# A change to a kernel

A Trainium2 kernel in raw Bass. Each change is traced through the code before it is run; then its result is given, and at the end why.

## The inputs

From the reference program:

~~~python
D_MODEL = 1024
BATCH = 1
SEQ = 256
DEPTH = 2
NORM_EPS = 1e-6
GLA_HEADS = 4
GLA_DV = D_MODEL // 8
GLA_DK = GLA_DV // 2
GLA_LOWRANK = 16
GLA_TAU = 16.0
GLA_CHUNK = 64
NSA_HEADS = 8
NSA_KV_GROUPS = 2
NSA_HEAD_DIM = D_MODEL // 16
CMP_BLOCK = 32
CMP_STRIDE = 16
CMP_HIDDEN = 4 * NSA_HEAD_DIM
SEL_BLOCK = 64
N_SELECT = 8
WINDOW = 512
Q_BLOCK = 128
D_INNER = 2 * D_MODEL
SSM_HEAD_DIM = 64
SSM_HEADS = D_INNER // SSM_HEAD_DIM
SSM_GROUPS = 4
SSM_STATE = 128
CONV_K = 4
SSM_CHUNK = 64
CONV_CH = D_INNER + 2 * SSM_GROUPS * SSM_STATE
FFN_DENSE = ((8 * D_MODEL // 3 + 127) // 128) * 128
N_EXPERTS = 8
TOP_K = 2
FFN_EXPERT = 7 * D_MODEL // 2
N_EVEN = (DEPTH + 1) // 2
N_ODD = DEPTH // 2
HYB_SPLITS = (GLA_HEADS * GLA_DK, GLA_HEADS * GLA_DK, GLA_HEADS * GLA_DV, GLA_LOWRANK, GLA_HEADS * GLA_DV,
              NSA_HEADS * NSA_HEAD_DIM, 6 * NSA_KV_GROUPS * NSA_HEAD_DIM, 3 * NSA_HEADS)
HYB_IN = sum(HYB_SPLITS)
SSM_SPLITS = (D_INNER, CONV_CH, SSM_HEADS)
def setup_inputs(seed=0):
    out = dict(first_inputs(seed))
    for name, value in second_inputs(seed + 1).items():
        if name != "x":
            out[name + "_2"] = value
    return out
def setup_inputs(seed=0):
    import zlib
    import numpy as np
    out = dict(_drawn_inputs(seed))
    spreads = {}
    factors = {'gla_gk_bias': 5.545,
     'nsa_cmp_pe': 5.256,
     'dense_mod_b': 2.887,
     'ssm_conv_b': 4.995,
     'ssm_d': 3.194,
     'moe_mod_b': 2.681,
     'gdn_norm_g_2': 8.0,
     'ffn_conv_b_2': 8.0}
    for name, (base, spread) in spreads.items():
        noise = np.random.default_rng([zlib.crc32(name.encode()), seed]).standard_normal(out[name].shape)
        drawn = base * np.exp(spread * noise) if base else spread * noise
        out[name] = __import__('jax').numpy.asarray(drawn.astype(out[name].dtype))
    for name, factor in factors.items():
        out[name] = (out[name] * factor).astype(out[name].dtype)
    return out
~~~

## The kernel

This version passes the check below. Parts that the changes do not touch are left out, as marked.

~~~python
import numpy as np
import concourse.bass as bass
from concourse import mybir
from concourse.alu_op_type import AluOpType as ALU
from contextlib import ExitStack, contextmanager
F32 = mybir.dt.float32
R32 = mybir.dt.float32r
AF = mybir.ActivationFunctionType
AX = mybir.AxisListType
D = 1024
T = 256
KC = 8
# ... lines 13 to 74 left out
    def __init__(self, book, sem, name, by=1):
        self.book, self.sem, self.name, self.by, self.n = book, sem, name, by, 0
    def up(self, event=None):
        self.n += self.by
        if event is not None:
            self.book.value[self.name, event] = self.n
        return self.sem, self.by
    def mark(self, event):
        self.book.value[self.name, event] = self.n
    def at(self, event):
        if self.book.counting:
            return self.sem, self.book.value.get((self.name, event), 1)
        return self.sem, self.book.value[self.name, event]
    def now(self):
        return self.sem, self.n
class Done:
    def then_inc(self, *sem):
        return self
DONE = Done()
NOTHING = (None, 0)
class Engine:
    def __init__(self, e):
        self.e, self.passed = e, {}
    def wait_ge(self, sem, n):
        if n > self.passed.get(sem, 0):
            self.passed[sem] = n
            if self.e:
                self.e.wait_ge(sem, n)
    def matmul(self, o, lhsT, rhs, start=True, stop=True, skip=False):
        return self.e.matmul(o, lhsT, rhs, start=start, stop=stop, skip_group_check=skip) if self.e else DONE
    def transpose(self, o, i, ident):
        n = i.shape[0]
        return self.e.transpose(o, i, ident[0:n, 0:n]) if self.e else DONE
    def activation(self, o, i, f, **kw):
        return self.e.activation(o, i, f, **kw) if self.e else DONE
    def table(self):
        return self.e.preload_act_table_set("natural_log_exp_and_others") if self.e else DONE
    def tensor_tensor(self, o, a, b, op):
        return self.e.tensor_tensor(o, a, b, op) if self.e else DONE
    def tensor_scalar(self, o, a, s1, op0, s2=None, op1=None):
        if not self.e:
            return DONE
# ... lines 117 to 122 stand in the diff
        return self.e.tensor_reduce(o, i, AX.X, op, negate=negate) if self.e else DONE
    def reciprocal(self, o, i):
        return self.e.reciprocal(o, i) if self.e else DONE
    def scan(self, o, a, b):
        return self.e.tensor_tensor_scan(o, a, b, 0.0, ALU.mult, ALU.add) if self.e else DONE
    def bn_stats(self, o, i):
        return self.e.bn_stats(o, i) if self.e else DONE
    def bn_aggr(self, o, i):
        return self.e.bn_aggr(o, i) if self.e else DONE
    def memset(self, o, v):
        return self.e.memset(o, v) if self.e else DONE
    def dma_start(self, o, i):
        return self.e.dma_start(o, i) if self.e else DONE
    def scatter_rows(self, o, rows, i):
        return self.e.indirect_dma_start(o, bass.IndirectOffsetOnAxis(ap=rows, axis=0), i, None) if self.e else DONE
    def gather_rows(self, o, i, rows):
        return self.e.indirect_dma_start(o, None, i, bass.IndirectOffsetOnAxis(ap=rows, axis=0)) if self.e else DONE
    def sem_inc(self, sem, n):
        return self.e.sem_inc(sem, n) if self.e else DONE
# ... lines 142 to 157 left out
    def __init__(self, i, t, was, signal=None, landed=NOTHING):
        self.i, self.t, self.was, self.landing, self.landed = i, t, was, signal, landed
# ... lines 160 to 164 left out
        self.now = [None] * len(self.tensors)
        self.next = 0
    def take(self, key, i=None):
        if i is None:
            i, self.next = self.next, (self.next + 1) % len(self.tensors)
        was = self.book.left.get((self.name, self.now[i]), NOTHING)
        assert self.book.counting or self.now[i] is None or was is not NOTHING, (self.now[i], key)
        self.now[i] = key
        self.book.place[self.name, key] = i
        return Place(i, self.tensors[i], was, self.landings[i] if self.landings else None)
    def of(self, key):
        i = self.book.place.get((self.name, key), 0) if self.book.counting else self.book.place[self.name, key]
        landed = self.landings[i].at(key) if self.landings else NOTHING
        return Place(i, self.tensors[i], NOTHING, None, landed)
    def leave(self, key, signal):
        self.book.left[self.name, key] = signal.now()
# ... lines 181 to 186 left out
    def take(self, key):
        i = self.numbers[self.k % len(self.numbers)]
        self.k += 1
        return self.ring.take(key, i)
# ... lines 191 to 209 left out
    def __init__(self, key, of, ks, cs, last, home=None, apart=0):
        self.apart = apart
        self.key, self.of, self.ks, self.cs, self.last, self.home = key, of, ks, cs, last, home
# ... lines 213 to 221 left out
def row_units(key, width, c0, per, last=True):
# ... lines 223 to 235 left out
class Units:
    def __init__(self, S, name, units, size, stack=None, slots=None, buffers=None, depth=NUNIT):
# ... lines 238 to 240 left out
        self.S, self.name, self.units = S, name, list(units)
# ... lines 242 to 260 left out
    def split_hi(self, e, n):
        u, S = self.units[n], self.S
# ... lines 263 to 266 left out
        e.activation(self.view(self.hi, n), u.raw(s.t), AF.Copy).then_inc(*S.a.up((self.name, "hi", n)))
    def low_signal(self, n):
        return self.S.g if n in self.on_gpsimd else self.S.v
    def split_lo(self, e, n):
        u, S = self.units[n], self.S
# ... lines 272 to 281 left out
    def columns(self, e, n, hT, hTl, o, c0=0, w=128, ready=None, idle=0):
        hi, lo = self.parts(e, n)
        idle_products(self.S.c, e, o[:, 0:128], idle)
        for k in range(KC):
            if ready:
                e.wait_ge(*ready(k))
# ... lines 288 to 303 left out
        self.gen, self.pace, self.calls, self.count, self.done = gen(self), (1, 1), 0, 0, set()
# ... lines 305 to 319 left out
class Kit:
    def __init__(self, nc, io, cn, out):
        self.nc, self.io, self.cn, self.out = nc, io, cn, out
# ... lines 323 to 326 left out
        psum = [self.ctx.enter_context(nc.psum_tensor(f"ps{i}", [128, 512], F32)) for i in range(8)]
        self.psum = self.ring("psum", psum)
        self.banks = self.pool(range(8))
        slots = self.sb("slots", [128, NSLOT, SLOT])
        self.slot = [slots[:, i, :] for i in range(NSLOT)]
        self.slots = self.ring("slots", self.slot, "weights")
        self.K = {}
# ... lines 334 to 336 left out
    def sb(self, name, shape, stack=None, dt=F32):
        return (self.ctx if stack is None else stack).enter_context(self.nc.sbuf_tensor(name, list(shape), dt))
# ... lines 339 to 344 left out
    def put(self, at, name, shape, dt=F32):
        with self.above(at) as stack:
            return self.sb(name, shape, stack, dt)
    def event_signal(self, name, by=1):
        s = Signal(self.book, self.ctx.enter_context(self.nc.semaphore(name)), name, by)
        self.signals.append(s)
        return s
# ... lines 352 to 360 left out
        self.K[name] = self.sb("k_" + (as_ or name), [128, self.cn[name].shape[1]], stack)
# ... lines 362 to 371 left out
    def load(self, e, key, src, of, pieces=None, slots=None):
# ... lines 373 to 386 left out
def norm_scalar(c, e, S, ready):
    e.wait_ge(*c.first.g.at("eps"))
    e.table()
    for h in range(2):
        e.wait_ge(*ready[h])
        e.activation(c.xn[:, h, :], c.X[:, h, :], AF.Square, accum_out=c.ssq[:, h:h + 1]).then_inc(*S.a.up())
        e.wait_ge(*S.a.now())
        e.activation(c.rst[:, h:h + 1], c.ssq[:, h:h + 1], AF.Ln, scale=1.0 / D, bias=c.eps[:, :]).then_inc(*S.a.up())
# ... lines 395 to 402 left out
def turn_tensor(c, e, S, src, ready, idle=(0, 0)):
    e.wait_ge(*c.ident_landed.at("ident"))
    for n in range(4):
        h, k0 = n // 2, n % 2 * 4
        ps = c.banks.take((S.name, "turned", n))
# ... lines 408 to 410 left out
        e.wait_ge(*ready[n * len(ready) // 4])
# ... lines 412 to 423 left out
def modulated_vector(c, e, S, name, hT, hTl, h):
    s1, s2 = c.s12[name]
    e.wait_ge(*columns_ready(c, name))
    e.wait_ge(*S.t.at(("turned", 2 * h)))
    for j in (4 * h, 4 * h + 1):
        n, i0, k, hs, x = modulated_piece(c, j)
        ps = c.psum.of((S.name, "turned", n))
        for i in range(2):
            e.tensor_scalar(x[:, i, :], ps.t[:, (i0 + i) * 128:(i0 + i + 1) * 128], s1[:, k + i:k + i + 1], ALU.mult, s2[:, k + i:k + i + 1], ALU.add).then_inc(*S.v.up(("modulated", j)))
# ... lines 433 to 438 left out
def modulated_scalar(c, e, S, name, hT, h, own_first=False):
    s1, s2 = c.s12[name]
    e.wait_ge(*columns_ready(c, name))
    def high(j):
        n, i0, k, hs, x = modulated_piece(c, j)
        e.wait_ge(*(S.v if n % 2 == 0 else S.a).at(("modulated", j)))
        e.activation(hT[:, k:k + 2, hs], x, AF.Copy).then_inc(*S.a.up(("HT", j)))
    for j in (4 * h + 2, 4 * h + 3):
# ... lines 447 to 449 left out
        ps = c.psum.of((S.name, "turned", n))
        e.wait_ge(*S.t.at(("turned", n)))
        for i in range(2):
            e.activation(x[:, i, :], ps.t[:, (i0 + i) * 128:(i0 + i + 1) * 128], AF.Identity, scale=s1[:, k + i:k + i + 1], bias=s2[:, k + i:k + i + 1]).then_inc(*S.a.up(("modulated", j)))
# ... lines 454 to 456 left out
def turned_scalar(c, e, S, hT):
    for n in range(4):
        h, k0 = n // 2, n % 2 * 4
        ps = c.psum.of((S.name, "turned", n))
        e.wait_ge(*S.t.at(("turned", n)))
        e.activation(hT[:, k0:k0 + 4, h * 128:(h + 1) * 128], ps.t[:, :].rearrange("p (a t) -> p a t", t=128), AF.Copy).then_inc(*S.a.up(("HT", n)))
# ... lines 463 to 466 left out
        ps = c.psum.of((S.name, "turned", n))
# ... lines 468 to 470 left out
def project_tensor(c, e, S, U, hi, lo, first, tiles, ready, banks=None, begin=None, after=None):
    count = len(tiles)
    o = {}
    def one(n, h):
        u_hi, u_lo = U.parts(e, first + n)
        hs = slice(h * 128, (h + 1) * 128)
        for f, g in enumerate(tiles[n]):
# ... lines 478 to 481 left out
            e.wait_ge(*ready(g))
            for i in range(2):
                cs = slice(i * 512, (i + 1) * 512)
# ... lines 485 to 488 left out
            for i in range(2):
                cs = slice(i * 512, (i + 1) * 512)
# ... lines 491 to 516 left out
def project_quarters(c, e, S, U, hi, lo, first, tiles, ready, banks=None, begin=None, after=None, hold=2):
    count = len(tiles)
    o = {}
    def one(n, h, i):
        u_hi, u_lo = U.parts(e, first + n)
        hs, cs = slice(h * 128, (h + 1) * 128), slice(i * 512, (i + 1) * 512)
        for f, g in enumerate(tiles[n]):
            start, end = n == 0 and f == 0, n == count - 1 and g == tiles[n][-1]
            e.wait_ge(*ready(g))
# ... lines 526 to 561 left out
def gated_vector(c, e, S, U, name, then):
    g = c.gates[GATE_SLOT[name]]
    c.side_v.until((name, "rows"))
    e.wait_ge(*c.side.v.at(("gate", name)))
    e.wait_ge(*S.t.at(("turned", 3)))
    for h in range(2):
        for i in range(2):
            cs = slice(i * 512, (i + 1) * 512)
# ... lines 570 to 573 left out
            e.tensor_tensor(c.xn[:, h, cs], ps.t[:, :], g[:, cs], ALU.mult).then_inc(*S.v.up())
            c.psum.leave((S.name, U.name, "sum", h, i), S.v)
            e.wait_ge(*S.v.now())
            e.tensor_tensor(c.X[:, h, cs], c.X[:, h, cs], c.xn[:, h, cs], ALU.add).then_inc(*S.v.up(("X", h)))
    S.v.mark("gated")
def first(c):
    io, K, X, xn = c.io, c.K, c.X, c.xn
    S = c.first = Stage(c, "first")
    for n in ("causal", "tie", "iota", "before", "ident"):
        c.const(n)
    ones = c.ones = c.sb("ones", [128, 128])
    parts = {
# ... lines 586 to 590 left out
        "m": [(n + "_mod_b", r128(io[n + "_mod_b"][0])) for n in ("hyb", "dense", "ssm", "moe")],
# ... lines 592 to 597 left out
                          (f"fconvb{l}", r128(io["ffn_conv_b_2"][l]))]
    parts["ln"] = [(f"ln{i}_{n}{l}", r128(io[f"ln{i}_{n}_2"][l])) for l in range(2) for i in (1, 2) for n in ("g", "b")]
    vec = c.vec = {}
    cols, count = {}, {}
    for block, ps in parts.items():
        count[block] = sum(s.shape[0] for _, s in ps)
        cols[block] = c.sb("v_" + block, [128, count[block]])
        at = 0
        for name, s in ps:
# ... lines 607 to 613 stand in the diff
    for i, n in enumerate(("hyb", "dense", "ssm", "moe")):
        s12[n] = [c.put(12 + i / 16 + j / 32, f"s{j + 1}_{n}", [128, KC]) for j in range(2)]
# ... lines 616 to 636 stand in the diff
        c.load(e, ("hyb_mod", 0), src(0, 0, 4), (4, D))
        c.load(e, ("hyb_mod", 1), src(0, 4, 4), (4, D))
        e.dma_start(X[:, :, :], io["x"][0].rearrange("(h p) d -> p h d", p=128)).then_inc(*x_landed.up("x"))
        c.load(e, ("hyb_mod", 2), src(1, 0, 4), (4, D))
        for (k, n), sig in zip(LATE, p3_landed):
            e.dma_start(p3[:, k:k + n, :], src(1, 4 + k, n)).then_inc(*sig.up("p3"))
        for n in ("causal", "tie", "iota", "before"):
            e.dma_start(K[n][:, :], c.cn[n]).then_inc(*const_landed.up("consts"))
    def rows_of(e, b):
        at = 0
        for _, s in parts[b]:
            e.dma_start(rows[b][at:at + s.shape[0], :], s).then_inc(*rows_landed[b].up("rows"))
            at += s.shape[0]
    def scalar(e):
        rows_of(e, "c")
# ... lines 652 to 658 stand in the diff
        n = count[b]
        e.wait_ge(*ps.was)
        e.wait_ge(*ident_landed.at("ident"))
        e.wait_ge(*rows_landed[b].at("rows"))
        e.transpose(ps.t[:, 0:n], rows[b][0:n, :], K["ident"]).then_inc(*S.t.up(("cols", b)))
    def turned(e, b):
        ps = c.psum.of(("cols", b))
# ... lines 666 to 698 stand in the diff
        e.tensor_scalar(sc_e[:, :], sc_e[:, :], 1.0, ALU.add).then_inc(*S.v.up())
        e.wait_ge(*S.v.now())
# ... lines 701 to 715 stand in the diff
                    x = p3[:, k - 4, :]
                else:
                    piece = ("hyb_mod", 2 * part + k // 4)
# ... lines 719 to 739 stand in the diff
    def jobs():
        for name, slot, third, which in SIDE:
# ... lines 742 to 748 stand in the diff
                free[2] = c.hyb.v.at("gated")
# ... lines 750 to 756 stand in the diff
            yield
            for n, (part, k) in enumerate(chunks):
                if n + 2 < len(chunks):
                    get(n + 2)
                yield
# ... lines 762 to 810 stand in the diff
            yield
            yield
            for n, (part, k) in enumerate(chunks):
# ... lines 814 to 832 stand in the diff
    c.side_gpsimd, c.side_vector, c.side_tensor = side_gpsimd, side_vector, side_tensor
    S.sync, S.tensor, S.vector, S.scalar, S.gpsimd = sync, tensor, vector, scalar, gpsimd
    return S
def hybrid(c):
    io, K, X, xn, vec, ones = c.io, c.K, c.X, c.xn, c.vec, c.ones
    F = c.first
    S = c.hyb = Stage(c, "hyb")
    v, a, t, g = S.v, S.a, S.t, S.g
    W = io["hyb_w_in"][0]
# ... lines 842 to 863 left out
    be, dec = c.sb("be", [128, 2, 4], ph), c.sb("dec", [128, 2, 4], ph)
# ... lines 865 to 895 left out
    Sc = c.sb("cs", [128, 2, 8, 16], pg)
# ... lines 897 to 923 left out
    def gpsimd(e):
# ... lines 925 to 928 left out
        e.dma_start(onr[:, :], io["gla_out_norm"][0].partition_broadcast(128)).then_inc(*gla_landed.up("consts"))
# ... lines 930 to 940 left out
    def tile_tensor(e, n):
# ... lines 942 to 956 left out
        ps = bk1.take(("hyb_tile", n))
# ... lines 958 to 960 left out
        if C <= n < KV0:
# ... lines 962 to 965 left out
            e.transpose(ps.t[0:64, 0:32], pe_sb[:, j, :], K["ident"]).then_inc(*t.up(("pe", j)))
    def tile_scalar(e, n):
# ... lines 968 to 977 left out
        ps = c.psum.of(("hyb_tile", n))
        x = ps.t[:, 0:256]
        if QK <= n < QK + 2:
            e.wait_ge(*t.at(("tile", n)))
            e.activation(q2[:, n - QK, :], x, AF.Copy, scale=0.125).then_inc(*a.up(("q2", n - QK)))
        elif Q <= n < C:
            e.wait_ge(*t.at(("tile", n)))
            e.activation(qT[:, n - Q, :], x, AF.Copy, scale=0.125).then_inc(*a.up(("qT", n - Q)))
        elif n in (KV0, KV1):
            j = 0 if n == KV0 else 1
            e.wait_ge(*t.at(("tile", n)))
            e.activation(kb[j][:, :], x, AF.Copy).then_inc(*a.up(("kb", j)))
        elif n in (KV0 + 1, KV1 + 1):
# ... lines 991 to 994 left out
            e.activation(vT[j][:, :], x, AF.Copy).then_inc(*a.up(("vT", j)))
# ... lines 996 to 1003 left out
        ps = None if R <= n < QK or V <= n < Q else c.psum.of(("hyb_tile", n))
# ... lines 1005 to 1085 left out
    def gla_scalar(e, n):
        if n == Z:
            e.table()
        elif n == GATES:
# ... lines 1090 to 1094 left out
            e.activation(za[:, :, :], za[:, :, :], AF.Ln, bias=1.0).then_inc(*a.up("softplus"))
# ... lines 1096 to 1100 left out
        elif GATES + 2 <= n < GATES + 4:
            for f in (n - GATES - 2,):
                for i in range(4):
                    e.activation(Ee[:, f, i * 64:(i + 1) * 64], cum[:, f, i * 64:(i + 1) * 64], AF.Exp, scale=-1.0 / 16, bias=be[:, f, i:i + 1]).then_inc(*a.up("Ee"))
    def norm_heads_scalar(e):
        sq, og8 = AT[:, :, :, :].rearrange("p g a v -> p (g a) v"), Og[:, :, :, :].rearrange("p h a v -> p (h a) v")
        e.wait_ge(*v.at(("Og", 1, 1)))
        for i in range(8):
            e.activation(sq[:, i, :], og8[:, i, :], AF.Square, accum_out=vs[:, i:i + 1]).then_inc(*a.up())
        e.wait_ge(*a.now())
        e.activation(vs[:, :], vs[:, :], AF.Ln, scale=1.0 / 128, bias=c.eps[:, :]).then_inc(*a.up())
        e.wait_ge(*a.now())
        e.activation(vs[:, :], vs[:, :], AF.Exp, scale=-0.5).then_inc(*a.up("gla_rst"))
    def scale_heads_scalar(e):
        og8 = Og[:, :, :, :].rearrange("p h a v -> p (h a) v")
        e.wait_ge(*a.at("gla_rst"))
        for i in range(8):
            e.activation(og8[:, i, :], og8[:, i, :], AF.Copy, scale=vs[:, i:i + 1]).then_inc(*a.up("Ogn"))
# ... lines 1119 to 1122 left out
    def gla_vector(e, n):
        if n == Z:
# ... lines 1125 to 1127 left out
            for f in range(2):
                e.tensor_scalar(zb[:, f, :], ps.t[:, f * 256:(f + 1) * 256], vec["gk_bias"][:, f:f + 1], ALU.add).then_inc(*v.up("zb"))
# ... lines 1130 to 1139 left out
            e.tensor_scalar(be[:, :, :], cum[:, :, :].rearrange("p f (n c) -> p f n c", c=64)[:, :, :, 63], 1.0 / 16, ALU.mult).then_inc(*v.up("be"))
# ... lines 1141 to 1182 left out
        ps = bk1.take(("hyb_vb", j))
# ... lines 1184 to 1189 left out
        ps = c.psum.of(("hyb_vb", j))
# ... lines 1191 to 1194 left out
        ps = bk1.take("hyb_gt")
# ... lines 1196 to 1201 left out
        ps = c.psum.of("hyb_gt")
# ... lines 1203 to 1219 left out
        ps = bk2.take(("nsa_hx", j))
# ... lines 1221 to 1227 left out
    def hidden_scalar(e, j):
        ps = c.psum.of(("nsa_hx", j))
        e.wait_ge(*t.at(("hx", j)))
        e.wait_ge(*v.at("zb"))
        e.activation(hx[:, j, :], ps.t[0:30, 0:256], AF.Copy).then_inc(*a.up(("hx", j)))
        c.psum.leave(("nsa_hx", j), a)
    def turn_hidden_tensor(e):
        ps = bk2.take("nsa_hid")
# ... lines 1236 to 1242 left out
        ps = c.psum.of("nsa_hid")
# ... lines 1244 to 1270 left out
        ps = bk2.take("nsa_kcT")
# ... lines 1272 to 1278 left out
        ps = bk2.take("nsa_vct")
# ... lines 1280 to 1285 left out
        ps = c.psum.of("nsa_kcT")
# ... lines 1287 to 1289 left out
        ps = c.psum.of("nsa_vct")
# ... lines 1291 to 1294 left out
        ps = [bk2.take(("nsa_Sc", gi)) for gi in range(2)]
# ... lines 1296 to 1339 left out
        ps = bk2.take("nsa_pc")
# ... lines 1341 to 1345 left out
    def turn_compressed_scalar(e):
        ps = c.psum.of("nsa_pc")
        e.wait_ge(*t.at("pc"))
        for hf in range(2):
            e.activation(PTc[hf][:, :], ps.t[:, hf * 128:(hf + 1) * 128], AF.Copy).then_inc(*a.up(("PTc", hf)))
# ... lines 1351 to 1406 left out
        ps = bkb[br].take(("nsa_p", br, hf, hd))
# ... lines 1408 to 1415 left out
        ps = c.psum.of(("nsa_p", br, hf, hd))
# ... lines 1417 to 1422 left out
        ps = bkb[br].take(("nsa_o", br, hf))
# ... lines 1424 to 1440 left out
        ps = c.psum.of(("nsa_o", br, hf))
# ... lines 1442 to 1594 left out
        c.side_banks = bs
# ... lines 1596 to 1603 left out
        project_quarters(c, e, S, O, mh, ml, 0, [[k] for k in range(8)], lambda k: v.at(("ml", k)), [[5, 6], [7, 2]], None, out_after)
        c.side_banks = c.banks
# ... lines 1606 to 1670 left out
    S.sync, S.tensor, S.vector, S.scalar, S.gpsimd = sync, tensor, vector, scalar, gpsimd
# ... lines 1672 to 1693 left out
def dense(c):
    io, X, xn = c.io, c.X, c.xn
    before = c.hyb
    S = c.dense = Stage(c, "dense")
# ... lines 1698 to 1800 left out
    S.early_vector, S.units, S.down = early_vector, U, NU
    S.sync, S.tensor, S.vector, S.scalar, S.gpsimd = sync, tensor, vector, scalar, gpsimd
    return S
def mamba(c):
    io, K, X, xn, vec, ones, gates = c.io, c.K, c.X, c.xn, c.vec, c.ones, c.gates
    before = c.dense
    S = c.mamba = Stage(c, "ssm")
    v, a, t, g = S.v, S.a, S.t, S.g
    W = io["ssm_w_in"][0]
# ... lines 1810 to 1879 left out
    bx, by, bt, bst = c.pool(range(0, 5)), c.pool([5]), c.pool([6]), c.pool([7])
# ... lines 1881 to 1923 left out
        ps = bx.take(("ssm", n))
# ... lines 1925 to 1943 left out
        ps = c.psum.of(("ssm", n))
# ... lines 1945 to 1957 left out
        ps = c.psum.of(("ssm", n))
# ... lines 1959 to 2049 left out
            e.tensor_copy(cmc[:, :, :].rearrange("p a b -> p (a b)"), ps.t[:, 64:128]).then_inc(*v.up("cols"))
# ... lines 2051 to 2118 left out
        project_tensor(c, e, S, U, yh, yl, OUT, [[k] for k in range(16)], lambda k: v.at(("yl", k // 4)), [[0, 1], [2, 3]],
                       None, lambda e, n: parts(part_tensor, e, OUT + n))
# ... lines 2121 to 2165 left out
    S.early_vector, S.units = early_vector, U
    S.sync, S.tensor, S.vector, S.scalar, S.gpsimd = sync, tensor, vector, scalar, gpsimd
    return S
def experts(c):
    io, K, X, xn, ones, gates = c.io, c.K, c.X, c.xn, c.ones, c.gates
    before = c.mamba
# ... lines 2172 to 2186 left out
    to, fro = c.sb("eto", [128, 4], ph, mybir.dt.int32), c.sb("efro", [128, 4], ph, mybir.dt.int32)
# ... lines 2188 to 2201 left out
    s1, s2 = c.s12["moe"]
# ... lines 2203 to 2221 left out
    def at(n):
        return n // PER, n % PER
# ... lines 2224 to 2237 left out
        return S is again or x in (0, NE - 1)
# ... lines 2239 to 2298 left out
        ps = ubanks.take((S.name, "hT", x, j))
# ... lines 2300 to 2305 left out
        ps = c.psum.of((S.name, "hT", x, j))
# ... lines 2307 to 2313 left out
        ps = c.psum.of((S.name, "hT", x, j))
# ... lines 2315 to 2317 left out
    def put_tensor(e, S, x):
        for hf in range(2):
            for i in range(2):
# ... lines 2321 to 2324 left out
                cs = slice(i * 512, (i + 1) * 512)
# ... lines 2326 to 2342 left out
    def use_tensor(e, S, W, n):
# ... lines 2344 to 2364 left out
        for f in range(2):
            r = 2 * d + f
            e.wait_ge(*S.v.at(("hTl", x, r // 4)))
            for i in range(2):
                cs = slice(i * 512, (i + 1) * 512)
# ... lines 2370 to 2373 left out
            for i in range(2):
                cs = slice(i * 512, (i + 1) * 512)
# ... lines 2376 to 2401 left out
    def rounded_sum_scalar(e, S, x):
        for i in range(2):
            cs = slice(i * 512, (i + 1) * 512)
            e.wait_ge(*S.v.at(("Y", x, i)))
            e.activation(Yh[:, cs], Y[:, cs], AF.Copy).then_inc(*S.a.up(("Yh", x, i)))
    def low_sum_vector(e, S, x):
        for i in range(2):
            cs = slice(i * 512, (i + 1) * 512)
# ... lines 2410 to 2488 left out
        ps = c.banks.take("moe_logits")
# ... lines 2490 to 2497 left out
        ps = c.banks.take("moe_pos")
# ... lines 2499 to 2513 left out
        ps = c.psum.of("moe_logits")
# ... lines 2515 to 2536 left out
        ps = c.psum.of("moe_pos")
# ... lines 2538 to 2560 left out
        e.tensor_copy(to[:, :], rowf[:, :]).then_inc(*v.up("to"))
# ... lines 2562 to 2571 left out
        e.tensor_tensor(gt[:, :, :], gt[:, :, :], bc(e1_[:, :], 2, 8), ALU.mult).then_inc(*v.up("gate"))
# ... lines 2573 to 2685 left out
def layer(c, l):
    io, K, X, xn, ones, vec = c.io, c.K, c.X, c.xn, c.ones, c.vec
    before = c.again if l == 0 else c.layer0
    S, F = Stage(c, f"layer{l}"), Stage(c, f"layer{l}_ffn")
# ... lines 2690 to 2700 left out
    def at(kb, name, shape, dt=F32):
        return c.put(B + kb, f"{name}{l}", shape, dt)
# ... lines 2703 to 2816 left out
    columns_landed, tables_landed, rows_landed, S.rows2_landed = [c.event_signal(f"{n}{l}_landed", 16) for n in ("columns", "tables", "norm1_rows", "norm2_rows")]
# ... lines 2818 to 3056 left out
    def part_scalar(e, what, *i):
# ... lines 3058 to 3111 left out
        if what == "p" and i[1] % 4:
# ... lines 3113 to 3117 left out
            e.activation(PT[:, hd:hd + 2, 0:hf + 1, :], ps.t[:, 0:256 * (hf + 1)].rearrange("p (a k q) -> p a k q", a=2, q=128), AF.Copy).then_inc(*a.up(("PT", hf)))
# ... lines 3119 to 3141 left out
    def part_vector(e, what, *i):
# ... lines 3143 to 3236 left out
        if what == "px":
            for h in range(2):
                hs = slice(h * 4, h * 4 + 4)
                name, x, done = ("XP", Xi, "X0") if i < 6 else ("PX", Xt, "Xt")
                ps = c.psum.of(key((name, i, h)))
                e.wait_ge(*(v.at((done, i - 1, h)) if i < 6 else a.at((done, i - 1, h))))
                e.wait_ge(*t.at((name, i, h)))
                e.tensor_tensor(flat(x[:, hs, :]), flat(x[:, hs, :]), ps.t[:, :], ALU.subtract).then_inc(*v.up((done, i, h)))
# ... lines 3245 to 3267 left out
        if what == "normed":
            hs = slice(4 * i, 4 * i + 4)
            e.wait_ge(*(v.at("og") if i else a.at("o0")))
            e.wait_ge(*t.at("o1" if i else "s1"))
# ... lines 3272 to 3352 left out
    def mix_scalar(e, ks):
        for k in ks:
            ps = c.psum.of(key("mT", k))
            e.wait_ge(*t.at(("mT", k)))
            e.activation(mh[:, k, :], ps.t[:, 0:256], AF.Copy).then_inc(*a.up(("mh", k)))
# ... lines 3358 to 3363 left out
    def post_scalar(e, which):
        e.table()
        for h in range(2):
            e.wait_ge(*v.at((which, "mv", h)))
            e.activation(rs_[:, h:h + 1], mv[:, h, 1:2], AF.Ln, bias=ln_eps[:, :]).then_inc(*a.up())
            e.wait_ge(*a.now())
            e.activation(rs_[:, h:h + 1], rs_[:, h:h + 1], AF.Exp, scale=-0.5).then_inc(*a.up((which, "rst", h)))
    def quarter_vector(e, units, h, i):
        cs = slice(i * 512, (i + 1) * 512)
        ps = c.psum.of(key(units.name, "sum", h, i))
        e.wait_ge(*t.at((units.name, "sum", h, i)))
        e.scalar_tensor_tensor(xn[:, h, cs], X[:, h, cs], ALPHA, ps.t[:, :], ALU.mult, ALU.add).then_inc(*v.up())
        c.psum.leave(key(units.name, "sum", h, i), v)
        e.wait_ge(*v.now())
        e.bn_stats(st[:, h, i, :], xn[:, h, cs]).then_inc(*v.up())
# ... lines 3379 to 3404 left out
    def post_vector(e, which, units, landed, h):
        for i in range(2):
            cs = slice(i * 512, (i + 1) * 512)
            ps = c.psum.of(key(units.name, "sum", h, i))
            e.wait_ge(*t.at((units.name, "sum", h, i)))
            e.scalar_tensor_tensor(xn[:, h, cs], X[:, h, cs], ALPHA, ps.t[:, :], ALU.mult, ALU.add).then_inc(*v.up())
            c.psum.leave(key(units.name, "sum", h, i), v)
            e.wait_ge(*v.now())
            e.bn_stats(st[:, h, i, :], xn[:, h, cs]).then_inc(*v.up())
# ... lines 3414 to 3417 left out
        for i in range(2):
            cs = slice(i * 512, (i + 1) * 512)
            e.scalar_tensor_tensor(xn[:, h, cs], xn[:, h, cs], mv[:, h, 0:1], lnr[:, 0, cs], ALU.subtract, ALU.mult).then_inc(*v.up())
            e.wait_ge(*v.now())
            e.wait_ge(*a.at((which, "rst", h)))
            e.scalar_tensor_tensor(X[:, h, cs], xn[:, h, cs], rs_[:, h:h + 1], lnr[:, 1, cs], ALU.mult, ALU.add).then_inc(*v.up((which, h, i)))
        v.mark((which, h))
    def hidden_split_scalar(e, i):
        e.wait_ge(*g.at(("h", i)))
        e.activation(fTh[:, i, :], cg[i % 3][:, :], AF.Copy).then_inc(*a.up(("fTh", i)))
# ... lines 3428 to 3435 left out
    def tensor(e):
# ... lines 3437 to 3444 left out
        for n in range(NF):
            for f in range(2):
                ps = c.banks.take(key("ffn", n, f))
                e.wait_ge(*ps.was)
                FU.columns(e, n, hF, hFl, ps.t[:, 0:256], f * 128, ready=lambda k: F.v.at(("HT", 4 + k // 2)), idle=0 if n or f else 6).then_inc(*t.up(("ffn_tile", n, f)))
# ... lines 3450 to 3480 left out
    def scalar(e):
# ... lines 3482 to 3507 left out
        for n in range(FFN_EARLY, len(FU) + AHEAD):
# ... lines 3509 to 3511 left out
            if 0 <= m < NF and m % 2:
                for f in range(2):
                    i = m - 1 + f
                    for what, x, k, r in (("cg", cg, m - 1, i), ("cu", cu, m, 22 + i)):
# ... lines 3516 to 3519 left out
                        e.activation(x[i % 3][:, :], ps.t[:, 0:256], AF.Identity, scale=w2_[:, r:r + 1], bias=wb[:, r:r + 1]).then_inc(*a.up((what, i)))
# ... lines 3521 to 3592 left out
def program(nc, io, cn, out):
# ... lines 3594 to 3596 left out
    last = stages[-1].result
    def sync(e):
        for s in stages:
            s.sync(e)
        for h in range(2):
            e.wait_ge(*last.v.at((last.x_event, h)))
# ... lines 3603 to 3634 left out
        def _(e):
            scalar(Engine(e))
        @block.gpsimd
        def _(e):
            gpsimd(Engine(e))
NAMES = ['x', 'c', 'hyb_norm', 'hyb_mod_w', 'hyb_mod_b', 'hyb_w_in', 'gla_gk_up', 'gla_gk_bias', 'gla_out_norm', 'nsa_cmp_pe',
         'nsa_cmp_w1', 'nsa_cmp_w2', 'hyb_w_out', 'dense_norm', 'dense_mod_w', 'dense_mod_b', 'dense_w_gu', 'dense_w_down',
         'ssm_norm', 'ssm_mod_w', 'ssm_mod_b', 'ssm_w_in', 'ssm_conv_w', 'ssm_conv_b', 'ssm_dt_bias', 'ssm_a_log', 'ssm_d',
         'ssm_gate_norm', 'ssm_w_out', 'moe_norm', 'moe_mod_w', 'moe_mod_b', 'moe_router', 'moe_w_gu', 'moe_w_down', 'final_norm',
# ... lines 3644 to 3650 stand in the diff
    return np.ascontiguousarray(a)
def kernel(**inputs):
    import concourse.bacc as bacc
    from concourse.bass_utils import run_bass_kernel_spmd
    nc = bacc.Bacc("TRN2", target_bir_lowering=False, num_devices=1)
    arrays, io, cn = {}, {}, {}
    for n in NAMES:
        a = laid_out(n, np.asarray(inputs[n]))
        arrays["in_" + n] = a
        io[n] = nc.dram_tensor("in_" + n, a.shape, mybir.dt.float32, kind="ExternalInput").ap()
# ... lines 3661 to 3663 left out
    out = nc.dram_tensor("out", (1, T, D), mybir.dt.float32, kind="ExternalOutput").ap()
# ... lines 3665 to 3667 left out
~~~

## The check

Each version is built for the chip and then run in the instruction-level simulator with its race detector on. The run must end, and the outputs must be finite and agree with the reference within bounds. A version can fail by a data race, a semaphore race, a deadlock, NaN or inf, wrong values, a read of memory that it has not written, or a refusal by the build. The simulator fills memory that was never written with NaN and refuses most reads of bytes that still belong to an earlier tile.

## Change 1, to the kernel above

~~~diff
--- before.py
+++ after.py
@@ -117,6 +117,8 @@
         return self.e.tensor_scalar(o, a, s1, None, op0) if op1 is None else self.e.tensor_scalar(o, a, s1, s2, op0, op1)
     def scalar_tensor_tensor(self, o, a, s, b, op0, op1):
         return self.e.scalar_tensor_tensor(o, a, s, b, op0, op1) if self.e else DONE
+    def product_sum(self, o, a, b, total):
+        return self.e.scalar_tensor_tensor(o, a, 1.0, b, ALU.mult, ALU.mult, accum_out=total) if self.e else DONE
     def tensor_copy(self, o, i):
         return self.e.tensor_copy(o, i) if self.e else DONE
     def tensor_reduce(self, o, i, op, negate=False):
@@ -607,7 +609,7 @@
             vec[name] = cols[block][:, at:at + s.shape[0]]
             at += s.shape[0]
     now, later = ("c", "a", "m"), ("b", "g0", "f0", "h0", "g1", "f1", "h1", "ln")
-    sc, sc_e = c.sb("sc", [128, KC]), c.sb("sc_e", [128, KC])
+    sc, sc_e, gcol = c.sb("sc", [128, KC]), c.sb("sc_e", [128, KC]), c.sb("gcol", [128, KC])
     c.ssq, c.rst, c.eps = c.sb("ssq", [128, 2]), c.sb("rst", [128, 2]), c.sb("eps", [128, 1])
     gates = c.gates = [c.put(4 * i, f"gate{i}", [128, D]) for i in range(3)]
     s12 = c.s12 = {}
@@ -616,21 +618,19 @@
     for l in range(2):
         for i in (1, 2):
             s12[f"ln{i}{l}"] = [vec[f"ln{i}_{n}{l}"] for n in ("g", "b")]
-    macc = c.put(12.5, "macc", [128, D])
+    scrow = c.put(12.5, "scrow", [128, D])
     beside = c.put(16.5, "beside", [128, 2, D])
     p3 = c.put(66.5, "p3", [128, 4, D])
     rows = {b: beside[:, 0, i * 128:(i + 1) * 128] for i, b in enumerate(now)}
     rows.update({b: gates[0][:, i * 128:(i + 1) * 128] for i, b in enumerate(later)})
-    accs = [gates[1], gates[2]]
     ident_landed, x_landed = c.event_signal("ident_landed", 16), c.event_signal("x_landed", 16)
     const_landed, p3_landed = c.event_signal("const_landed", 16), [c.event_signal(f"p3{i}_landed", 16) for i in range(3)]
     rows_landed = {b: c.event_signal(f"rows_{b}_landed", 16) for b in parts}
     c.ident_landed, c.x_landed, c.const_landed = ident_landed, x_landed, const_landed
     side = c.side = Stage(c, "side")
     beside_landed = [c.event_signal(f"beside{i}_landed", 16) for i in range(3)]
-    bias_landed = {n: c.event_signal(f"gate_{n}_landed", 16) for n in s12}
     W = io["hyb_mod_w"][0]
-    src = lambda part, k, n: W[k * 128:(k + n) * 128, part * D:(part + 1) * D].rearrange("(a p) n -> p a n", p=128)
+    src = lambda part, k, n: W[part, k * 128:(k + n) * 128, :].rearrange("(a p) n -> p a n", p=128)
     LATE = ((0, 2), (2, 1), (3, 1))
     def sync(e):
         e.dma_start(K["ident"][:, :], c.cn["ident"]).then_inc(*ident_landed.up("ident"))
@@ -652,7 +652,13 @@
         e.table()
         e.wait_ge(*S.v.at(("cols", "c")))
         e.activation(sc_e[:, :], vec["c"], AF.Exp, scale=-1.0).then_inc(*S.a.up("exp"))
-        for b in now[1:] + later:
+        rows_of(e, "a")
+        for i in range(2):
+            ps = c.psum.of(("scrow", i))
+            e.wait_ge(*S.t.at(("scrow", i)))
+            e.activation(scrow[:, i * 512:(i + 1) * 512], ps.t[:, :], AF.Copy).then_inc(*S.a.up("scrow"))
+            c.psum.leave(("scrow", i), S.a)
+        for b in now[2:] + later:
             rows_of(e, b)
     def turn(e, b, pool):
         ps = pool.take(("cols", b))
@@ -666,33 +672,31 @@
         e.wait_ge(*S.t.at(("cols", b)))
         e.tensor_copy(cols[b][:, :], ps.t[:, 0:count[b]]).then_inc(*S.v.up(("cols", b)))
         c.psum.leave(("cols", b), S.v)
-    def column_sums(e, sig, acc, ready, name, part, pool, ready4=NOTHING):
-        ps = pool.take(("mod", name, part))
-        e.wait_ge(*ps.was)
-        e.wait_ge(*S.g.at("ones"))
-        e.wait_ge(*ready)
-        for i in range(8):
-            if i == 4:
-                e.wait_ge(*ready4)
-            m = e.matmul(ps.t[:, i:i + 1], acc[:, i * 128:(i + 1) * 128], ones[:, 0:1])
-        m.then_inc(*sig.up(("mod", name, part)))
-    def column_done(e, tsig, vsig, name, part):
+    def spread(e, sig, name, ready, cols, pool):
+        for i in range(2):
+            ps = pool.take((*name, i))
+            e.wait_ge(*ps.was)
+            e.wait_ge(*ident_landed.at("ident"))
+            e.wait_ge(*ready)
+            for b in range(4):
+                k = 4 * i + b
+                m = e.matmul(ps.t[:, b * 128:(b + 1) * 128], cols[:, k:k + 1].to_broadcast([128, 128]), K["ident"][:, :])
+            m.then_inc(*sig.up((*name, i)))
+    def column_done(e, sig, name, part):
         s1, s2 = s12[name]
-        ps = c.psum.of(("mod", name, part))
-        e.wait_ge(*tsig.at(("mod", name, part)))
+        s_ = s1 if part else s2
+        e.wait_ge(*sig.now())
         e.wait_ge(*S.v.at(("cols", "m")))
-        s_ = s1 if part else s2
-        e.tensor_tensor(s_[:, :], ps.t[:, 0:8], vec[name + "_mod_b"][:, part * 8:part * 8 + 8], ALU.add).then_inc(*vsig.up(("mod", name, part)))
-        c.psum.leave(("mod", name, part), vsig)
+        e.tensor_tensor(s_[:, :], s_[:, :], vec[name + "_mod_b"][:, part * 8:part * 8 + 8], ALU.add).then_inc(*sig.up(("mod", name, part)))
         if part:
-            e.wait_ge(*vsig.now())
-            e.scalar_tensor_tensor(s1[:, :], s1[:, :], 1.0, vec[name + "_norm"], ALU.add, ALU.mult).then_inc(*vsig.up(("mod", name, "cols")))
+            e.wait_ge(*sig.now())
+            e.scalar_tensor_tensor(s1[:, :], s1[:, :], 1.0, vec[name + "_norm"], ALU.add, ALU.mult).then_inc(*sig.up(("mod", name, "cols")))
     def tensor(e):
-        for b in now:
+        turn(e, "c", c.banks)
+        spread(e, S.t, ("scrow",), S.v.at("sc"), sc, c.banks)
+        for b in now[1:]:
             turn(e, b, c.banks)
-        column_sums(e, S.t, accs[0], S.v.at(("acc", 0)), "hyb", 0, c.banks)
         turn_tensor(c, e, c.hyb, xn, [c.hyb.v.at(("xn", h)) for h in range(2)], (10, 0))
-        column_sums(e, S.t, accs[1], S.v.at(("acc", 1, 0)), "hyb", 1, c.banks, S.v.at(("acc", 1)))
     def vector(e):
         turned(e, "c")
         e.wait_ge(*S.a.at("exp"))
@@ -701,15 +705,14 @@
         e.reciprocal(sc_e[:, :], sc_e[:, :]).then_inc(*S.v.up())
         e.wait_ge(*S.v.now())
         e.tensor_tensor(sc[:, :], sc_e[:, :], vec["c"], ALU.mult).then_inc(*S.v.up("sc"))
-        e.wait_ge(*S.v.now())
+        e.wait_ge(*S.a.at("scrow"))
         for part in range(2):
-            held = NOTHING
             for k in range(8):
                 if part and k >= 4:
                     if k == 4:
                         for b in now[1:]:
                             turned(e, b)
-                        column_done(e, S.t, S.v, "hyb", 0)
+                        column_done(e, S.v, "hyb", 0)
                         for h in range(2):
                             norm_vector(c, e, c.hyb, h)
                     e.wait_ge(*p3_landed[max(0, k - 5)].at("p3"))
@@ -719,21 +722,11 @@
                     s = c.slots.of(piece)
                     e.wait_ge(*s.landed)
                     x = s.t[:, k % 4 * D:(k % 4 + 1) * D]
-                acc = accs[part][:, :]
-                e.wait_ge(*held)
-                if k == 0:
-                    e.tensor_scalar(acc, x, sc[:, 0:1], ALU.mult).then_inc(*S.v.up(("acc", part)))
-                elif part and k == 7:
-                    for i in range(2):
-                        cs = slice(i * 512, (i + 1) * 512)
-                        e.scalar_tensor_tensor(acc[:, cs], x[:, cs], sc[:, k:k + 1], acc[:, cs], ALU.mult, ALU.add).then_inc(*S.v.up(("acc", 1) if i else ("acc", 1, 0)))
-                else:
-                    e.scalar_tensor_tensor(acc, x, sc[:, k:k + 1], acc, ALU.mult, ALU.add).then_inc(*S.v.up(("acc", part)))
-                held = S.v.now()
+                e.product_sum(x, x, scrow[:, :], s12["hyb"][1 - part][:, k:k + 1]).then_inc(*S.v.up())
                 if k % 4 == 3 and not (part and k == 7):
                     c.slots.leave(piece, S.v)
         S.v.mark("early")
-        column_done(e, S.t, S.v, "hyb", 1)
+        column_done(e, S.v, "hyb", 1)
     def gpsimd(e):
         e.memset(ones[:, :], 1.0).then_inc(*S.g.up("ones"))
         e.memset(c.eps[:, :], EPS).then_inc(*S.g.up("eps"))
@@ -742,7 +735,7 @@
             chunks = [(p, k) for p in which for k in range(KC)]
             yield name, slot, [beside[:, 0, :], beside[:, 1, :], gates[third][:, :]], chunks
     def side_gpsimd(e, me):
-        free = [S.t.at(("cols", now[-1])), NOTHING, S.t.at(("mod", "hyb", 1))]
+        free = [S.t.at(("cols", now[-1])), NOTHING, NOTHING]
         for name, slot, bufs, chunks in jobs():
             w = io[name + "_mod_w"][0]
             if name == "moe":
@@ -750,7 +743,7 @@
             def get(n):
                 part, k = chunks[n]
                 e.wait_ge(*free[n % 3])
-                e.dma_start(bufs[n % 3], w[k * 128:(k + 1) * 128, part * D:(part + 1) * D]).then_inc(*beside_landed[n % 3].up((name, n)))
+                e.dma_start(bufs[n % 3], w[part, k * 128:(k + 1) * 128, :]).then_inc(*beside_landed[n % 3].up((name, n)))
             get(0)
             yield
             get(1)
@@ -762,49 +755,42 @@
                 free[n % 3] = side.v.at((name, n))
                 if k == KC - 1:
                     if part == 2:
-                        e.wait_ge(*free[2])
-                        if name == "hyb":
-                            e.wait_ge(*S.t.at(("cols", later[-1])))
-                        if name == "dense":
-                            e.wait_ge(*S.t.at(("mod", "hyb", 0)))
-                        e.dma_start(gates[slot][:, :], io[name + "_mod_b"][0, 2 * D:3 * D].partition_broadcast(128)).then_inc(*bias_landed[name].up("bias"))
+                        if name == "ssm":
+                            e.wait_ge(*free[2])
                         yield
-                    yield
-                    yield
+                        yield
                     me.done.add((name, "rows" if part == 2 else ("cols", part)))
     def side_vector(e, me):
-        last = NOTHING
+        spread_before = NOTHING
         for name, slot, bufs, chunks in jobs():
+            s1, s2 = s12[name]
             yield
             yield
             for n, (part, k) in enumerate(chunks):
                 yield
+                e.wait_ge(*S.a.at("scrow"))
                 e.wait_ge(*beside_landed[n % 3].at((name, n)))
-                if k == 0:
-                    e.wait_ge(*last)
-                    e.tensor_scalar(macc[:, :], bufs[n % 3], sc[:, 0:1], ALU.mult).then_inc(*side.v.up((name, n)))
-                else:
-                    e.wait_ge(*side.v.at((name, n - 1)))
-                    e.scalar_tensor_tensor(macc[:, :], bufs[n % 3], sc[:, k:k + 1], macc[:, :], ALU.mult, ALU.add).then_inc(*side.v.up((name, n)))
+                if part == 2:
+                    e.wait_ge(*spread_before)
+                e.product_sum(bufs[n % 3], bufs[n % 3], scrow[:, :], (s2, s1, gcol)[part][:, k:k + 1]).then_inc(*side.v.up((name, n)))
                 if k < KC - 1:
                     continue
-                if part == 2:
-                    yield
+                if part < 2:
+                    column_done(e, side.v, name, part)
+                    me.done.add((name, ("cols", part)))
+                    continue
+                e.wait_ge(*side.v.now())
+                e.tensor_tensor(gcol[:, :], gcol[:, :], vec[name + "_mod_b"][:, 16:24], ALU.add).then_inc(*side.v.up(("gcol", name)))
                 yield
                 yield
-                if part < 2:
-                    column_done(e, side.t, side.v, name, part)
-                    last = side.t.at(("mod", name, part))
-                    me.done.add((name, ("cols", part)))
-                    continue
+                if name == "hyb":
+                    e.wait_ge(*S.t.at(("cols", later[-1])))
                 for i in range(2):
                     ps = c.psum.of(("gate", name, i))
-                    g = gates[slot][:, i * 512:(i + 1) * 512]
                     e.wait_ge(*side.t.at(("gate", name, i)))
-                    e.wait_ge(*bias_landed[name].at("bias"))
-                    e.tensor_tensor(g, g, ps.t[:, :], ALU.add).then_inc(*side.v.up(("gate", name)))
+                    e.tensor_copy(gates[slot][:, i * 512:(i + 1) * 512], ps.t[:, :]).then_inc(*side.v.up(("gate", name)))
                     c.psum.leave(("gate", name, i), side.v)
-                last = side.t.at(("gate", name, 1))
+                spread_before = side.t.at(("gate", name, 1))
                 me.done.add((name, "rows"))
     def side_tensor(e, me):
         for name, slot, bufs, chunks in jobs():
@@ -814,19 +800,12 @@
                 yield
                 if k < KC - 1:
                     continue
-                if part == 2:
-                    yield
+                if part < 2:
+                    me.done.add((name, ("cols", part)))
+                    continue
                 yield
                 yield
-                if part < 2:
-                    column_sums(e, side.t, macc, side.v.at((name, n)), name, part, c.side_banks)
-                    me.done.add((name, ("cols", part)))
-                    continue
-                for i in range(2):
-                    ps = c.side_banks.take(("gate", name, i))
-                    e.wait_ge(*ps.was)
-                    e.wait_ge(*side.v.at((name, n)))
-                    e.matmul(ps.t[:, :], ones[:, :], macc[:, i * 512:(i + 1) * 512]).then_inc(*side.t.up(("gate", name, i)))
+                spread(e, side.t, ("gate", name), side.v.at(("gcol", name)), gcol, c.side_banks)
                 me.done.add((name, "rows"))
     c.vectors_tensor = lambda e, i, pool: turn(e, later[i], pool)
     c.vectors_vector = lambda e, i: turned(e, later[i])
@@ -3644,7 +3623,9 @@
          'w_in_2', 'gdn_conv_w_2', 'gdn_a_log_2', 'gdn_dt_bias_2', 'gdn_norm_g_2', 'w_out_2', 'ln1_g_2', 'ln1_b_2', 'w_up_2',
          'ffn_conv_w_2', 'ffn_conv_b_2', 'w_down_2', 'ln2_g_2', 'ln2_b_2']
 def laid_out(name, a):
-    if name == "moe_w_gu":
+    if name in ("hyb_mod_w", "dense_mod_w", "ssm_mod_w", "moe_mod_w"):
+        a = a.reshape(1, D, 3, D).transpose(0, 2, 3, 1)
+    elif name == "moe_w_gu":
         a = a.reshape(NE, KC, 128, 14, 512).transpose(0, 3, 2, 1, 4).reshape(1, NE, 14, 128, KC * 512)
     elif name == "moe_w_down":
         a = a.reshape(NE, 7, 4, 128, D).transpose(0, 1, 3, 2, 4).reshape(1, NE, 7, 128, 4 * D)
~~~

### Trace

1. The hunks in order.
- `Engine.product_sum`: `scalar_tensor_tensor` with scalar 1.0, mult, mult and `accum_out`.
- `gcol` [128, 8], 32 B per partition, is new.
- `macc` becomes `scrow` at the same place 12.5 and size. `accs` and `bias_landed` go. `src` indexes `W[part, rows, :]`.
- `scalar`: `rows_of("a")`, then two copies PSUM to `scrow`, then the other rows.
- `column_sums` becomes `spread`. `column_done` now adds in place in `s_`.
- `tensor`, `vector`: banks retaken in another order, and the accumulation becomes `product_sum`.
- `side_gpsimd`, `side_vector`, `side_tensor`: source slices, yields, `free[2]`, bias DMA removed, `gcol` path added.
- `laid_out`: the four mod weights are transposed.

2. Layout. `a.reshape(1, D, 3, D).transpose(0, 2, 3, 1)` yields [1, part, out, in]; the flat column was part*1024 + out. `W[part, 128k:128k+128, :]` puts output 128k+p on partition p with the 1024 inputs along the row. `src(0, 0, 4)` becomes [128, 4, 1024], the shape loaded before. The side slice is [128, 1024]. The sum over the row of weight times silu(c) is output 128k+p, which belongs in column k of `s1` or `s2`. The part mapping `s12["hyb"][1 - part]` gives s2 for part 0 and s1 for part 1, as `s_ = s1 if part else s2` does. The tuple `(s2, s1, gcol)[part]` agrees.

3. Does `spread` give the row? `lhsT = cols[:, k:k+1].to_broadcast([128,128])`, rhs = ident: out[m, n] = sum over p of cols[p, k]*ident[p, n] = cols[n, k]. For i=0 the values k = 0..3 fill columns 0..511; for i=1 k = 4..7. So `scrow[:, 128k+n]` = sc[n, k], on every partition. Each matmul fills 128 fp32 columns of one bank. Every one has start set, which clears bits and not data as the Trainium skill's PSUM page says, and no group accumulates, so the four blocks survive. The single increment sits on the last matmul of each bank; the TensorE page says matmuls complete in program order.

4. Startup order, run by hand. Tensor: turn c (bank 0), spread (1, 2) after `S.v.at("sc")`, a (3), m (4), turned 0..3 (5, 6, 7, 0). The old order also made nine takes, so `c.banks` continues at the same number. Bank 0's second take waits on the vector's release of `("cols", "c")`, done at the start.
Scalar: exp after cols c, DMA rows a, wait `("scrow", i)`, copy, then rows m. Vector: cols c, sc, then `S.a.at("scrow")`. Is there a circle? Tensor needs sc, which needs exp, which precedes the scalar's scrow wait. Rows m are issued after the scrow copies, and tensor reaches turn m only after spread. Vector reads cols a and m at part 1, k=4. Nothing points backwards. `at("scrow")` holds the second copy's count, since `up` overwrites the event, so both halves are written.

5. `product_sum(x, x, scrow, ...)` writes over the weights. For k = 0..3 of part 0, x is a quarter of a slot, and `c.slots.leave(piece, S.v)` at k=3 follows the writing instructions, so the next load waits for them. For part 1, k = 4..7, x is `p3`; `S.v.mark("early")` comes after the k=7 increment. The operands are fp32 SBUF, equal shapes, total [128, 1]; element-for-element in place with no shift. That `accum_out` adds up along the row under this builder is not shown by printed lines; the Trainium skill speaks of an accumulator output without naming its operation here.

6. The adds. Same-engine reads after writes need a semaphore by the VectorE page's DRAIN warning. `column_done` opens with `e.wait_ge(*sig.now())`, which covers all eight columns, and waits again before the `ADD, mult` line. It waits `("cols", "m")`, and "a" (where the norms would come before it) precedes m in `now`. For the gate, `e.wait_ge(*side.v.now())` precedes the `gcol` add, and cols m were waited for by this engine in `column_done("hyb", 0)`. `[:, 16:24]` lies inside 24 columns of a 3072 bias.

7. Can `gcol` be overwritten while TensorE still reads it? Next job's part 2 waits `spread_before = side.t.at(("gate", name, 1))`, the last matmul reading `gcol`. `NOTHING` for the first job is (None, 0), and 0 > 0 is false, so no wait is emitted. This closes.

8. The gate copy into `gates[slot]`. For hyb, `gates[0]` held the later rows; `S.t.at(("cols", later[-1]))` is now waited by the vector itself, where the bias DMA waited before and the vector waited on that DMA. So no new dependency in kind. For dense, `gates[1]` no longer holds an accumulator, so the removed `("mod", "hyb", 0)` wait has nothing to guard. For ssm, `gates[2]` is also the third buffer: chunk 23 has 23 % 3 = 2; all its chunks are consumed by the vector before the `gcol` add, tensor waits for that, and the copy waits for tensor. `free[2]` starting as `NOTHING` matches `gates[2]` no longer being acc 1.

9. The remaining `if name == "ssm": e.wait_ge(*free[2])`: is it needed? For moe `free[2]` is replaced by `c.hyb.v.at("gated")`, so chunk 2 of moe would otherwise increment `beside_landed[2]` unordered with the wait for ssm chunk 23. The kept line orders them. Other jobs carry `free` across unchanged, so each DMA into a buffer follows the consumption of its previous content.

10. Yields. gpsimd: two, one per chunk, two at the end of part 2. Vector: two, one per chunk, two before the copy. Tensor: its visible tail has one per chunk and two before `spread`. The three advance alike, and at the copy's step tensor issues `spread` in the matching step, as before. Column sums no longer take side banks, so rotation in later stages shifts; every take still waits `ps.was`. Which later bank meets which holder stands in left-out lines.

11. The removed `e.wait_ge(*S.g.at("ones"))` was TensorE's first wait on the ones memset. Later readers: `norm_scalar` waits `eps`, the memset after `ones` on the same signal (count 2 against 1); xn then follows from the scalar's result, and `turn_tensor` waits `ready` for xn before its transposes. So later uses of `ones` are ordered. The idle products at the head of `turn_tensor` come before or near that wait; their operand is in left-out lines, though the function opens with the ident wait. This stays open.

12. Weighing. No printed line gives a fault. The riskiest new access is the in-place product over `gates[2]` and its overwriting by the copy, closed by the `("gate", name, i)` wait behind `("gcol", name)`. What remains uncertain is the idle products' operand, the shifted bank rotation and the accumulator's meaning. The forecast is that the version will pass; a data race on `ones` ranks next.

Verdict before the run: it passes the check (chance of passing: 76 in 100).

### Result

The version passed the check.

## Why change 1 passed

A near version failed with a semaphore race:

~~~text
SemaphoreRace: DVE (I-20433) waits for semaphore $130 beside2_landed >= 288, which can be met by Pool (I-29250) (incremented it to 288) and also by Pool (I-29256) (incremented it to 304): on hardware the wait may pass after either.
~~~

From that version to this one:

~~~diff
--- before.py
+++ after.py
@@ -756,4 +756,6 @@
                 if k == KC - 1:
                     if part == 2:
+                        if name == "ssm":
+                            e.wait_ge(*free[2])
                         yield
                         yield
~~~

The place most easily broken is the change of job from ssm to moe on `beside_landed[2]`. Normally `get(n)` waits `free[n % 3]`, so a buffer's next load is issued only after the vector consumed its last one. For moe that entry is replaced: `free[2] = c.hyb.v.at("gated")`. That signal says nothing about ssm's last chunk, 23, and 23 % 3 = 2.

The kept lines `if name == "ssm": e.wait_ge(*free[2])` close this. By then `free[2]` is `side.v.at(("ssm", 23))`, and the vector increments that only after passing its own wait on `beside2_landed`. Only then can Pool issue moe's chunk 2.

The near version differs by just those two lines. Its message has DVE waiting for 288, the 18th load, while another Pool DMA takes the count to 304, the 19th. The ssm 23 and moe 2 pair is likely: it fits 2 hyb, 8 dense and 8 ssm loads if hyb has only part 2, but `SIDE` is not printed.

The deciding rule comes from the message: a wait must not be meetable by an increment it did not count, so such an increment must be ordered after the wait or after the increments the wait counted. The DMA page agrees, since a second DMA in flight can fill the first one's count. Before the change, `e.wait_ge(*free[2])` ahead of the bias DMA gave this order for every job.

On a chip. No chip run of this version is shown, and a pass in the simulator leaves that open.

The trace in hindsight. The forecast was right. Step 9 decided it: it names ssm chunk 23, moe chunk 2 and the line between them, which is the near version's failure. The pass settles, for the checker, step 11's doubt about the idle products and `ones`, step 10's shifted bank rotation and step 5's `accum_out` as a row sum. Those three rested on left-out lines or unseen builder behaviour, and step 8's slot numbers rested on the unprinted `SIDE`. The idle operand and the later bank holders are still not printed, so the pass shows only that nothing was reported there.

To carry over. When a change removes a DMA and its neighbouring waits, check whether any of those waits also kept a later DMA from incrementing a semaphore still being waited on, above all where a loop replaces a buffer's release signal between jobs.
